# A change to a kernel

A Trainium2 kernel in raw Bass. Each change is traced through the code before it is run; then its result is given, and at the end why.

## The inputs

From the reference program:

~~~python
D_MODEL = 1024
BATCH = 1
SEQ = 2048
DEPTH = 1
DEC_BATCH = 8
DEC_SEQ = 4
PAST_LEN = 4096
PAGE_SIZE = 128
HEAD_DIM = 64
W_ATTN = D_MODEL // 2
N_HEADS_A = W_ATTN // HEAD_DIM
W_RG = D_MODEL - W_ATTN
N_RG_BLOCKS = 8
RG_BLOCK = W_RG // N_RG_BLOCKS
CONV_WIDTH = 4
RG_C = 8.0
Q_BLOCK = 128
N_GROUPS = 4
EXPERTS_PER_GROUP = 8
N_EXPERTS = N_GROUPS * EXPERTS_PER_GROUP
TOP_K = 2
D_EXPERT = D_MODEL // 2
EXPERT_BLOCK = 128
RMS_EPS = 1e-6
D_IN = 3 * W_ATTN + 2 * W_RG
SB_BIAS_NEAR = -2.0
SB_BIAS_FAR = -9.0
kernel_name = 'hymba_stickbreak_rglru_hmoe_step'
~~~

The reference program's inputs, by name, type and shape:

~~~text
x_prompt: float32 [1, 2048, 1024]
x_sample: float32 [8, 4, 1024]
cache_k: float32 [1, 320, 128, 8, 64]
cache_v: float32 [1, 320, 128, 8, 64]
state_conv: float32 [1, 8, 3, 512]
state_h: float32 [1, 8, 512]
page_table: int32 [8, 32]
c_prompt: float32 [1, 1024]
c_sample: float32 [8, 1024]
w_ada: float32 [1, 1024, 6144]
b_ada: float32 [1, 6144]
norm_mix: float32 [1, 1024]
norm_ffn: float32 [1, 1024]
w_in: float32 [1, 1024, 2560]
sb_bias: float32 [1, 8]
norm_attn: float32 [1, 8, 64]
conv_w: float32 [1, 4, 512]
conv_b: float32 [1, 512]
rg_wa: float32 [1, 8, 64, 64]
rg_ba: float32 [1, 512]
rg_wx: float32 [1, 8, 64, 64]
rg_bx: float32 [1, 512]
rg_lambda: float32 [1, 512]
norm_rg: float32 [1, 512]
w_out: float32 [1, 1024, 1024]
w_group: float32 [1, 1024, 4]
b_group: float32 [1, 4]
w_router: float32 [1, 1024, 32]
b_router: float32 [1, 32]
w1: float32 [1, 32, 1024, 512]
w3: float32 [1, 32, 1024, 512]
w2: float32 [1, 32, 512, 1024]
final_norm: float32 [1024]
~~~

## The kernel

This version passes the check below. Parts that the changes do not touch are left out, as marked.

~~~python
import math
from contextlib import ExitStack
import numpy as np
import concourse.bass as bass
from concourse import mybir
F32 = mybir.dt.float32
BF16 = mybir.dt.bfloat16
I32 = mybir.dt.int32
U32 = mybir.dt.uint32
ALU = mybir.AluOpType
ACT = mybir.ActivationFunctionType
AX_X = mybir.AxisListType.X
P = 128
D = 1024
KC = D // P
SEQ = 2048
BS, TS = 8, 4
NS = BS * TS
NTOK = SEQ + NS
PAST, PAGE = 4096, 128
NPAGES = PAST // PAGE
NPHYS = 320
H, DH = 8, 64
WA = H * DH
# ... lines 25 to 28 left out
NG, EPG = 4, 8
NE = NG * EPG
DE = D // 2
EC = DE // P
STRIPS = 2
G = P // STRIPS
XW = D // STRIPS
# ... lines 36 to 41 left out
GRP = 512
NGRP = SEQ // GRP
TPG = GRP // P
NT = SEQ // P
NTL = NT + 1
SCALE = float(DH) ** -0.5
# ... lines 48 to 56 left out
WCOL = {"q": 0, "k": WA, "v": 2 * WA, "xr": 3 * WA, "yb": 3 * WA + WR}
def ds(start, size):
    return bass.ds(start, size)
# ... lines 60 to 64 left out
    def sb(self, name, shape, dt=F32):
        return self.stack.enter_context(self.nc.sbuf_tensor(name, shape, dt))
    def ps(self, name, shape, dt=F32):
        return self.stack.enter_context(self.nc.psum_tensor(name, shape, dt))
# ... lines 69 to 98 left out
        s_xs, s_sqs, s_rss, s_xns, s_xTs = (k.sem(f"p1_{n}") for n in ("xs", "sqs", "rss", "xns", "xTs"))
# ... lines 100 to 214 left out
                dve.tensor_scalar(keep["nbiasP"][:, :], keep["biasP"][:, :], -1.0, None, ALU.mult)
# ... lines 216 to 287 left out
        bank = [k.ps(f"bank{i}", [P, 512]) for i in range(8)]
# ... lines 289 to 308 left out
        rows = lambda name: io[name][0, 0].rearrange("(g j p) h d -> g p j (h d)", j=TPG, p=P)
        cols = lambda ap: ap.rearrange("(f p) (g t) -> g p f t", p=P, t=GRP)
# ... lines 311 to 422 left out
                    def values(first, last):
                        for j in range(first, last):
                            wait_made(act, f"v{j}", g)
                            act.activation(v_st[:, j, :], bank[JOB[f"v{j}"] % 8][:, :], ACT.Copy).then_inc(act_out, 1)
# ... lines 427 to 513 left out
def sample_projection_phase(nc, io, keep, sems):
    with ExitStack() as stack:
# ... lines 516 to 530 left out
        ps = {n: k.ps(f"ps3_{n}", [P, 512]) for n in ("pj", "pv", "pT", "g", "rms", "mod0", "mod1")}
# ... lines 532 to 544 left out
        with nc.Block() as block:
# ... lines 546 to 565 left out
            def _(pool):
                b_ada = io["b_ada"]
                for group in range(2):
                    for b in range(4):
                        at = 2 * D + 2 * D * group + 512 * b
# ... lines 571 to 576 left out
            def _(act):
# ... lines 578 to 582 left out
                for f in range(FC):
                    act.activation(ra[:, f, :], ps["g"][:, f * NS:f * NS + NS], ACT.Sigmoid, bias=vcol("rg_ba", f))
                    at = (FC + f) * NS
# ... lines 586 to 600 left out
            def _(pe):
# ... lines 602 to 622 left out
                for n in range(2):
                    for f in range(FC):
                        at = (n * FC + f) * NS
# ... lines 626 to 639 left out
            def _(dve):
# ... lines 641 to 667 left out
                for pair in range(H // 2):
                    for half in range(2):
                        rows = slice(64 * half, 64 * half + 64)
# ... lines 671 to 701 left out
                dve.tensor_copy(conv_l[:, :, 0:BS * (CONV - 1)].rearrange("p f (b j) -> p f b j", b=BS), ext[:, :, :, TS:]).then_inc(s["last"], 1)
# ... lines 703 to 715 left out
def attention_phase(nc, io, keep):
    PAIRS, TPAIRS, PPI = H // 2, NT // 2, 20
    ITEMS = [(pair, tp, c) for pair in range(PAIRS) for tp in range(TPAIRS) for c in range(tp // 2, -1, -1)]
    M = len(ITEMS)
    N = 4 * M
    PPC = 4
    CH = PPC * PAGE
    NY = PAST // CH
    NU = 2 * NY
    FIRST, WINDOW, TICKS = 3, 19, N + 8
    def place(n):
        return divmod(n - FIRST, WINDOW) if n >= FIRST else (-1, 0)
    EVENTS = []
# ... lines 729 to 744 left out
    EVENT = {name: e for e, (name, _) in enumerate(EVENTS)}
    with ExitStack() as stack:
        k = Kit(nc, stack)
        shared = keep["w13_0"][:, :, :, :].rearrange("p c a n -> p (c a n)")
        kT = [shared[:, SEQ * i:SEQ * i + SEQ] for i in range(2)]
        qT = [shared[:, SEQ * (2 + i):SEQ * (2 + i) + SEQ] for i in range(2)]
        vv = [k.sb(f"vv{i}", [P, NT, P]) for i in range(2)]
        mask, identb = k.sb("mask", [P, P], BF16), k.sb("identb", [P, P], BF16)
        zeros = k.sb("zeros", [P, D // 2])
        take = [k.sb(f"take{i}", [P, GRP]) for i in range(4)]
        leave = [k.sb(f"leave{i}", [P, GRP]) for i in range(4)]
        left = [k.sb(f"left{i}", [P, GRP + 1]) for i in range(4)]
# ... lines 757 to 763 stand in the diff
        s_wT, wT_n = k.sb("s_wT", [P, PPC, P]), k.sb("n_wT", [4 * TS, P])
        wide_n, strip = k.sb("n_wide", [P, 4, TS]), k.sb("strip", [P, 4])
        v_new = k.sb("v_new", [4 * TS, WA])
        bias, nbias = k.sb("s_bias", [P, 1]), k.sb("s_nbias", [P, 1])
        gain = k.sb("s_gain", [P, DH])
        tok, low = k.sb("tok", [TS, P], BF16), k.sb("low", [TS, TS], BF16)
        band, own = k.sb("band", [P, 4, H]), k.sb("own", [P, H])
# ... lines 771 to 778 stand in the diff
            k.sem(f"p4_{n}") for n in ("set", "z", "lv", "tk", "in", "sc", "w", "t", "cd", "ca", "pv", "o", "fill"))
        s_kq = [k.sem(f"p4_kq{i}") for i in range(2)]
        s_v = [k.sem(f"p4_v{i}") for i in range(2)]
        s_pg, s_small, s_vn, s_band, s_nb, s_sw, s_nw, s_spv, s_nv, s_so, s_os, s_rs, s_on = (
            k.sem(f"p5_{n}") for n in ("pg", "small", "vn", "band", "nb", "sw", "nw", "spv", "nv", "so", "os", "rs", "on"))
        s_kp = [k.sem(f"p5_k{i}") for i in range(2)]
        s_vp = [k.sem(f"p5_v{i}") for i in range(2)]
        ident, oT = keep["ident"], keep["oT"]
        cache = {name: io[name][0].rearrange("n p h d -> n p (h d)") for name in ("cache_k", "cache_v")}
        def item(n):
            pair, tp, c = ITEMS[n // 4]
            tile, par = n % 4 // 2, n % 2
            t = 2 * tp + tile
            return pair, t, c, par, (P * (t % TPG + 1) if c == t // TPG else GRP)
        def turned(eng, *name):
            eng.wait_ge(s_t, EVENT[name] + 1)
        def copied(eng, *name):
            e = EVENT[name]
# ... lines 797 to 803 stand in the diff
                number = eng.value_load(pages[0:1, first + i:first + i + 1], min_val=0, max_val=NPHYS - 1)
                eng.dma_start(dst[:, i, :], cache[which][ds(number, 1)].rearrange("a p n -> (a p) n")).then_inc(sem, 16)
        with nc.Block() as block:
            @block.sync
            def _(sp):
                def load(pair):
                    i, rows = pair % 2, slice(P * pair, P * pair + P)
                    if pair >= 2:
                        sp.wait_ge(s_z, 4 * PPI * (pair - 1))
                    sp.dma_start(qT[i], io["qT_d"][rows, :]).then_inc(s_kq[i], 16)
                    sp.dma_start(kT[i], io["kT_d"][rows, :]).then_inc(s_kq[i], 16)
                    if pair >= 2:
                        sp.wait_ge(s_pv, PPI * (pair - 1))
                    sp.dma_start(vv[i][:, :, :], io["v_prompt"][0, 0].rearrange("(t p) h d -> p t (h d)", p=P)[:, :, rows]).then_inc(s_v[i], 16)
# ... lines 818 to 828 left out
                for j in range(4):
                    at = slice(32 * j, 32 * j + 32)
# ... lines 831 to 853 left out
            def _(pool):
# ... lines 855 to 873 left out
                pool.affine_select(out=band[:, :, :], in_=band[:, :, :], compare_op=ALU.is_ge, fill=0.0, base=TS - 1,
# ... lines 875 to 886 stand in the diff
                    _, t, c, par, cols = item(n)
                    m = n // 4
                    turned(act, "turn", n)
                    if m >= 2:
                        act.wait_ge(s_pv, m - 1)
                    act.activation(wT[m % 2][par][:, 0:cols // P, t % 2, :], bank("turn", n)[:, 0:cols].rearrange("p (j q) -> p j q", q=P),
                                   ACT.Copy).then_inc(s_ca, 1)
                def k_turn(u, p):
                    turned(act, "k_turn", u, p)
                    if u:
                        turned(act, "scores", u - 1)
                    act.activation(kTs[p // FC][:, p % FC, :], bank("k_turn", u, p)[:, :], ACT.Copy).then_inc(s_ca, 1)
# ... lines 899 to 905 stand in the diff
                    if u:
                        turned(act, "w_turn", u - 1)
                    z = bank("scores", u)
                    act.activation(s_leave[:, :], z[:, :], ACT.Sigmoid, scale=-SCALE, bias=nbias[:, 0:1])
                    act.activation(s_take[:, :], z[:, :], ACT.Sigmoid, scale=SCALE, bias=bias[:, 0:1]).then_inc(s_ca, 1)
                def new_scores(hb):
# ... lines 912 to 918 left out
                    act.activation(take_n[:, :], z[:, 0:TS], ACT.Sigmoid, scale=SCALE, bias=bias[:, 0:1]).then_inc(s_ca, 1)
                def normalise(hb):
# ... lines 921 to 923 left out
                    act.activation(ssq[:, 0:1], ssq[:, 0:1], ACT.Sqrt, bias=keep["eps"][:, 0:1]).then_inc(s_rs, 1)
                def outputs(m):
                    pair, tp, c = ITEMS[m]
                    if c == 0:
# ... lines 928 to 944 stand in the diff
                        turn(n - 3)
                    u, p = place(n - 1)
                    if p == 2 and 1 <= u <= NU:
                        w_turn(u - 1)
                    if p < 4 * FC and p not in (3, 7, 11) and 0 <= u < NU:
                        k_turn(u, p)
                    if p == 16 and u in (0, NY):
                        new_scores(u // NY)
                    if p == 17 and 0 <= u < NU:
# ... lines 954 to 959 stand in the diff
            def _(dve):
                def first(n):
                    _, t, c, _, cols = item(n)
                    if n >= 4:
                        dve.wait_ge(s_w, n - 3)
                    if c == t // TPG:
                        dve.memset(left[n % 4][:, cols:cols + 1], 1.0).then_inc(s_in, 1)
                    else:
                        dve.tensor_copy(left[n % 4][:, GRP:], left[n % 4][:, 0:1]).then_inc(s_in, 1)
                def weights(n):
                    cols = item(n)[4]
                    dve.wait_ge(s_tk, n + 1)
                    dve.wait_ge(s_sc, n + 1)
                    dve.tensor_tensor(take[n % 4][:, 0:cols], take[n % 4][:, 0:cols], left[n % 4][:, 1:cols + 1], ALU.mult).then_inc(s_w, 1)
                def turn(n):
                    _, t, c, par, cols = item(n)
                    m = n // 4
                    turned(dve, "turn", n)
                    if m >= 2:
                        dve.wait_ge(s_pv, m - 1)
                    dve.tensor_copy(wT[m % 2][par][:, 0:cols // P, t % 2, :],
                                    bank("turn", n)[:, 0:cols].rearrange("p (j q) -> p j q", q=P)).then_inc(s_cd, 1)
                def k_turn(u, p):
                    turned(dve, "k_turn", u, p)
                    if u:
                        turned(dve, "scores", u - 1)
                    dve.tensor_copy(kTs[p // FC][:, p % FC, :], bank("k_turn", u, p)[:, :]).then_inc(s_cd, 1)
                def new_turn(hb):
                    turned(dve, "new_turn", hb)
                    if hb:
                        dve.wait_ge(s_nv, hb)
                    dve.tensor_copy(wT_n[:, :], bank("new_turn", hb)[0:4 * TS, 0:P]).then_inc(s_cd, 1)
                def new_scan(hb):
                    copied(dve, "new_scores", hb)
                    dve.tensor_tensor_scan(left_n[:, 0:TS][:, ::-1], leave_n[:, ::-1], leave_n[:, ::-1], left_n[:, TS:],
                                           ALU.mult, ALU.bypass)
                    dve.drain()
                    dve.tensor_tensor(take_n[:, :], take_n[:, :], left_n[:, 1:], ALU.mult)
                    dve.tensor_copy(s_left[:, 0:1], left_n[:, 0:1])
                    dve.drain()
                    dve.tensor_tensor(wide_n[:, :, :], strip[:, :].unsqueeze(2).to_broadcast([P, 4, TS]),
                                      take_n[:, :].unsqueeze(1).to_broadcast([P, 4, TS]), ALU.mult).then_inc(s_nw, 1)
                def scan(u):
                    if u:
                        dve.wait_ge(s_sw, u)
                    dve.tensor_copy(s_left[:, CH:], s_left[:, 0:1])
                    dve.drain()
                    copied(dve, "scores", u)
                    dve.tensor_tensor_scan(s_left[:, 0:CH][:, ::-1], s_leave[:, ::-1], s_leave[:, ::-1], s_left[:, CH:],
                                           ALU.mult, ALU.bypass)
# ... lines 1010 to 1016 stand in the diff
                    dve.tensor_reduce(o_row[:, :], o_all[:, :, :].rearrange("p h d -> p d h"), AX_X, ALU.add).then_inc(s_os, 1)
                def scaled(hb):
                    dve.wait_ge(s_rs, hb + 1)
                    dve.reciprocal(ssq[:, 1:2], ssq[:, 0:1])
                    dve.drain()
                    dve.scalar_tensor_tensor(out=o_row[:, :], in0=o_row[:, :], scalar=ssq[:, 1:2], in1=gain[:, :],
                                             op0=ALU.mult, op1=ALU.mult).then_inc(s_on, 1)
                def out(hb):
                    turned(dve, "out", hb)
                    src = bank("out", hb)[0:DH, 0:P].rearrange("d (j f two q) -> d two f j q", j=4, f=FC, two=2)
                    for par in range(2):
                        dst = keep["oT_new"][64 * par:64 * par + 64, :, :].rearrange("d f (b t) -> d f b t", b=BS)
                        last = dve.tensor_copy(dst[:, :, 4 * hb:4 * hb + 4, :], src[:, par])
                    last.then_inc(s_cd, 1)
# ... lines 1031 to 1036 stand in the diff
                        dve.wait_ge(s_in, n + 1)
                        dve.tensor_tensor_scan(left[n % 4][:, 0:cols][:, ::-1], leave[n % 4][:, 0:cols][:, ::-1], leave[n % 4][:, 0:cols][:, ::-1],
                                               left[n % 4][:, cols:cols + 1], ALU.mult, ALU.bypass).then_inc(s_sc, 1)
                    if n == 1:
                        dve.wait_ge(s_small, 16 * 8)
                        dve.wait_ge(s_band, 1)
                        dve.tensor_scalar(nbias[:, :], bias[:, :], -1.0, None, ALU.mult).then_inc(s_nb, 1)
                        dve.tensor_reduce(own[:, :], band[:, :, :].rearrange("p j h -> p h j"), AX_X, ALU.add)
                        dve.tensor_reduce(strip[:, :], band[:, :, :], AX_X, ALU.add)
# ... lines 1046 to 1078 stand in the diff
                    t = 2 * tp + tile
                    diagonal = c == tp // 2
# ... lines 1081 to 1097 stand in the diff
                    to = free("turn", n)
# ... lines 1099 to 1123 stand in the diff
                    if f == 0:
                        pe.wait_ge(s_kp[g % 2], 64 * (g // 2) + 64)
                    to = free("k_turn", u, p)
                    for i in range(PPC):
                        mm = pe.transpose(to[:, i * P:i * P + P], kp[g % 2][:, i, f * P:f * P + P], ident[:, :])
                    mm.then_inc(s_t, 1)
                def sample_scores(u):
# ... lines 1131 to 1134 left out
                    for f in range(FC):
                        for j in range(4):
                            mm = pe.matmul(z[32 * j:32 * j + 32, :], keep["q_blk"][:, 4 * hb + j, f, :], kTs[j][:, f, :],
                                           start=(f == 0), stop=(f == FC - 1), skip_group_check=True)
                    mm.then_inc(s_t, 1)
                def w_turn(u):
                    pe.wait_ge(s_sw, u + 1)
                    to = free("w_turn", u)
# ... lines 1143 to 1156 stand in the diff
                    for j in range(4):
                        b = 4 * hb + j
                        for f in range(FC):
                            pe.matmul(z[32 * j:32 * j + 32, 0:TS], keep["q_blk"][:, b, f, :], keep["kT_new"][:, f, TS * b:TS * b + TS],
                                      start=(f == 0), stop=False, skip_group_check=True)
                    if hb == 0:
                        pe.wait_ge(s_band, 1)
                    pe.matmul(z[:, 0:TS], tok[:, :], low[:, :], start=False, stop=True, skip_group_check=True).then_inc(s_t, 1)
                def new_turn(hb):
                    pe.wait_ge(s_nw, hb + 1)
                    pe.transpose(free("new_turn", hb)[0:4 * TS, 0:P], wide_n[:, :, :].rearrange("p j t -> p (j t)"), ident[:, :]).then_inc(s_t, 1)
                def new_values(hb):
# ... lines 1169 to 1172 left out
                    pe.matmul(sob[:, :], wT_n[:, :], v_new[:, :], start=True, stop=False, skip_group_check=True).then_inc(s_nv, 1)
                def out(hb):
# ... lines 1175 to 1185 stand in the diff
                    if p == 0 and u in (1, NY + 1):
                        new_turn(u // NY)
                    if p == 0 and u in (NY + 1, NU + 1):
                        out(u // NY - 1)
                    if p == 2 and 1 <= u <= NU:
                        w_turn(u - 1)
                    if p < 4 * FC and 0 <= u < NU:
                        k_turn(u, p)
                    if p == 16 and u in (0, NY):
# ... lines 1195 to 1208 stand in the diff
        w_out = k.sb("w_out", [P, KC, D])
        w_r = k.sb("w_r", [P, KC, RW])
# ... lines 1211 to 1217 left out
        x1 = [k.sb(f"x1_6{i}", [P, D]) for i in range(2)]
        xn = [k.sb(f"xn2_{i}", [P, D]) for i in range(3)]
        junk = k.sb("junk6", [P, D], BF16)
        ssq = [k.sb(f"ssq6{i}", [P, 2]) for i in range(2)]
        xT = k.sb("xT6", [P, KC, P])
        tri, onesb = k.sb("tri", [P, P], BF16), k.sb("onesb", [P, P], BF16)
        iota_i, iota = k.sb("iota_i", [P, NE], I32), k.sb("iota", [P, NE])
# ... lines 1225 to 1228 left out
        gf, vfa = k.sb("gf", [P, 1]), k.sb("vfa", [P, NTL, 2])
        hot4, sel, e8 = k.sb("hot4", [P, NG]), k.sb("sel", [P, NG, EPG]), k.sb("e8", [P, EPG])
        hot = [k.sb(f"hot{i}", [P, 2, NE]) for i in range(2)]
        both = k.sb("both", [P, NE], BF16)
        cnt, place, pick = k.sb("cnt", [P, NE]), k.sb("place", [P, NE]), k.sb("pick", [P, NE])
# ... lines 1234 to 1238 left out
        ex4, sexp, e1, den = (k.sb(n, s) for n, s in (("ex4", [P, NTL, NG]), ("sexp", [P, NTL]), ("e1", [P, NTL]), ("den", [P, NTL])))
        tb = k.ps("tb6", [P, 512])
        pb = [k.ps(f"pb6{i}", [P, 512]) for i in range(2)]
        xb = [k.ps(f"xb6{i}", [P, 512]) for i in range(2)]
# ... lines 1243 to 1249 stand in the diff
        ident, oT = keep["ident"], keep["oT"]
        gates = keep["gates"]
        rows = {P: keep["rowsP"], NS: keep["rowsS"]}
        R_GATE1, R_SHIFT2, R_SCALE2 = 0, 1, 2
# ... lines 1254 to 1256 left out
        size = [NS] + [P] * NT
        row0 = [SEQ] + [t * P for t in range(NT)]
        with nc.Block() as block:
            @block.sync
            def _(sp):
                sp.dma_start(nf_row[:, :], io["norm_ffn"].to_broadcast([P, D])).then_inc(s["small"], 16)
# ... lines 1263 to 1293 left out
            def _(pool):
                pool.dma_start(keep["rowsS"][:, :, :], io["mod_d"][1:, :].unsqueeze(1).to_broadcast([BS, TS, 4 * D])).then_inc(s["rows"], 16)
                pool.dma_start(keep["rowsP"][:, :, :], io["mod_d"][0:1, :].to_broadcast([P, 4 * D])).then_inc(s["rows"], 16)
                pool.memset(w_r[:, :, NG:8], 0.0).then_inc(s["set"], 1)
                pool.memset(b_r[:, NG:8], -3.0e38).then_inc(s["set"], 1)
                pool.iota(iota_i[:, :], pattern=[[1, NE]], base=0, channel_multiplier=0).then_inc(s["set"], 1)
# ... lines 1300 to 1310 left out
                pool.drain().then_inc(s["hd"], 1)
# ... lines 1312 to 1321 stand in the diff
                    pool.wait_ge(s["dst"], i + 1)
                    for j in range(2):
# ... lines 1324 to 1334 stand in the diff
            def _(act):
                def heads_squared(i):
                    t = i - 1
                    if t > 0:
                        act.wait_ge(s["oT"], t)
                    act.activation(o_sq[:, :, :], oT[:, :, t * P:t * P + P], ACT.Square, scale=1.0 / math.sqrt(DH)).then_inc(s["oh"], 1)
                def heads_rooted(i):
                    act.wait_ge(s["oT"], i)
                    if i > 1:
                        act.wait_ge(s["fe"], i - 1)
                    act.activation(o_rs[:, :, :], tb[:, :].rearrange("p (f n) -> p f n", f=FC), ACT.Sqrt, bias=keep["eps"][:, 0:1]).then_inc(s["or"], 1)
                def squared(i):
                    n = size[i]
                    act.wait_ge(s["x1"], i + 1)
                    act.activation(junk[0:n, :], x1[i % 2][0:n, :], ACT.Square, scale=1.0 / math.sqrt(D), accum_out=ssq[i % 2][0:n, 0:1])
                    act.drain()
                    act.activation(ssq[i % 2][0:n, 0:1], ssq[i % 2][0:n, 0:1], ACT.Sqrt, bias=keep["eps"][0:n, 0:1]).then_inc(s["xs"], 1)
                def rows_turned(i):
                    n = size[i]
                    act.wait_ge(s["xT"], i + 1)
                    if i > 0:
                        act.wait_ge(s["lg"], i)
                    for h in range(2):
                        last = act.activation(xT[:, 4 * h:4 * h + 4, 0:n], xb[h][:, 0:4 * n].rearrange("p (c n) -> p c n", c=4), ACT.Copy)
                    last.then_inc(s["xe"], 1)
                heads_squared(1)
# ... lines 1361 to 1370 stand in the diff
                act.activation(ex4[:, :, :], ex4[:, :, :], ACT.Exp)
                act.activation(e1[:, :], e1[:, :], ACT.Exp).then_inc(s["ge"], 1)
            @block.tensor
            def _(pe):
                def heads_summed(i):
                    pe.wait_ge(s["oh"], i)
                    pe.wait_ge(s["hd"], 1)
                    if i > 1:
                        pe.wait_ge(s["or"], i - 1)
                    pe.matmul(tb[:, :], heads[:, :], o_sq[:, :, :].rearrange("p f n -> p (f n)"), start=True, stop=True).then_inc(s["oT"], 1)
                def out_product(i, half):
                    n = size[i]
                    if i >= 1:
                        pe.wait_ge(s["fe"], i)
# ... lines 1385 to 1405 left out
                def logits(i):
                    n = size[i]
                    pe.wait_ge(s["xe"], i + 1)
# ... lines 1409 to 1422 left out
                    pe.matmul(cb[:, 64:64 + NE], onesb[0:n, :], both[0:n, :], start=True, stop=True).then_inc(s["cb"], 1)
# ... lines 1424 to 1435 stand in the diff
                        logits(r - 1)
            @block.vector
            def _(dve):
                def features(i):
# ... lines 1440 to 1443 left out
                    if i > 2:
                        dve.wait_ge(s["mm1"], i - 1)
                    a = VEC_ROWS["norm_attn"][0]
                    for f in range(FC):
                        last = dve.scalar_tensor_tensor(out=featT[i % 2][:, f, :], in0=oT[:, f, t * P:t * P + P], scalar=keep["vecT"][:, a + f:a + f + 1],
                                                        in1=o_rs[:, f, :], op0=ALU.mult, op1=ALU.mult)
                    last.then_inc(s["fe"], 1)
                def residual(i, half):
                    n = size[i]
                    cols = slice(half * 512, half * 512 + 512)
                    dve.wait_ge(s[f"mm{half}"], i + 1)
                    dve.tensor_tensor(t1[0:n, cols], pb[half][0:n, :], rows[n][0:n, R_GATE1, cols], ALU.mult).then_inc(s[f"ev{half}"], 1)
# ... lines 1456 to 1460 left out
                    if half == 1:
                        add.then_inc(s["x1"], 1)
                def normed(i):
                    n = size[i]
                    dve.wait_ge(s["xs"], i + 1)
                    dve.reciprocal(ssq[i % 2][0:n, 1:2], ssq[i % 2][0:n, 0:1])
                    dve.drain()
# ... lines 1468 to 1474 stand in the diff
                    h = hot[i % 2]
# ... lines 1476 to 1480 left out
                    dve.max_index(gi[p, :], m8a[p, i, :], lga[p, i, 0:8])
# ... lines 1482 to 1488 stand in the diff
                    dve.drain()
# ... lines 1490 to 1505 left out
                    dve.tensor_tensor(both[p, :], h[p, 0, :], h[p, 1, :], ALU.add).then_inc(s["both"], 1)
                def placed(i):
# ... lines 1508 to 1524 left out
                dve.wait_ge(s["rows"], 32)
                for n in (NS, P):
                    dve.scalar_tensor_tensor(out=rows[n][0:n, R_SCALE2, :], in0=rows[n][0:n, R_SCALE2, :], scalar=1.0, in1=nf_row[0:n, :],
                                             op0=ALU.add, op1=ALU.mult)
                dve.drain()
# ... lines 1530 to 1535 stand in the diff
                        chosen(r - 2)
                    if r + 1 < NTL:
# ... lines 1538 to 1545 stand in the diff
                dve.drain()
                dve.tensor_scalar(place[:, :], cnt[:, :], 1.0 / G, float(G - 1) / G - 0.5 + 1.0 / (2 * G), ALU.mult, ALU.add)
                dve.drain()
                dve.tensor_scalar(place[:, :], place[:, :], 1.0, None, ALU.max)
# ... lines 1550 to 1589 left out
def experts_phase(nc, io, keep, sems):
    SLOTS = 3
    with ExitStack() as stack:
# ... lines 1593 to 1595 left out
        xT = k.sb("xT7", [P, XW // P, P])
# ... lines 1597 to 1601 left out
        tb = [k.ps(f"tb7_{half}", [P, 512]) for half in range(2)]
# ... lines 1603 to 1611 left out
        def experts(eng, body, before=None):
# ... lines 1613 to 1621 left out
        with nc.Block() as block:
# ... lines 1623 to 1671 left out
            def _(act):
                def turned(n):
                    act.wait_ge(s["xT"], n + 2)
                    act.activation(xT[:, :, :], xb[:, :].rearrange("p (c n) -> p c n", n=P), ACT.Copy).then_inc(s["xe"], 1)
# ... lines 1676 to 1683 left out
            def _(pe):
                def turn(n):
                    pe.wait_ge(s["in"], 32 * n + 32)
                    for c in range(XW // P):
                        mm = pe.transpose(xb[:, c * P:c * P + P], x_in[:, c * P:c * P + P], ident[:, :])
                    mm.then_inc(s["xT"], 1)
                def hidden(i, half, chunks):
                    for c in chunks:
                        for q in range(STRIPS):
                            cols = slice(q * (DE // STRIPS) + half * P, q * (DE // STRIPS) + half * P + P)
# ... lines 1694 to 1699 left out
                def out(i, n, half):
                    pe.wait_ge(s["he"], 2 * n + half + 1)
                    for q in range(STRIPS):
                        for p in range(STRIPS):
                            mm = pe.matmul(yb[p * G:p * G + G, :], hT[:, half, q * G:q * G + G], w2[i][:, q * (EC // STRIPS) + half, p * XW:p * XW + XW],
                                           start=(half == 0 and q == 0), stop=(half == 1 and q == STRIPS - 1))
                    return mm
# ... lines 1707 to 1734 left out
                    def turned(half):
                        dve.wait_ge(s["hT"], 2 * n + half + 1)
                        dve.tensor_copy(hT[:, half, :], tb[half][:, 0:P]).then_inc(s["he"], 1)
# ... lines 1738 to 1751 left out
        x1 = [keep["x1_s"]] + [keep["x1_a" if t < 8 else "x1_b" if t < 12 else "x1_c"][:, t % 4 + 4 * (4 <= t < 8), :] for t in range(NT)]
# ... lines 1753 to 1759 left out
        rows = {P: keep["rowsP"], NS: keep["rowsS"]}
        dest_u, gates = keep["ydest_u"], keep["gates"]
        y_out = io["y_prompt"][0]
        size = [NS] + [P] * NT
# ... lines 1764 to 1853 left out
        keep = {
            "ident": k.sb("ident", [P, P]), "ones": k.sb("ones", [P, P]), "eps": k.sb("eps", [P, 1]),
            "vecT": k.sb("vecT", [P, NVEC]), "biasP": k.sb("biasP", [P, H]), "nbiasP": k.sb("nbiasP", [P, H]),
        }
# ... lines 1858 to 1883 left out
            keep["oT"] = Kit(nc, inner, clears=False).sb("oT", [P, FC, SEQ])
# ... lines 1885 to 1928 left out
~~~

## The check

Each version is built for the chip and then run in the instruction-level simulator with its race detector on. The run must end, and the outputs must be finite and agree with the reference within bounds. A version can fail by a data race, a semaphore race, a deadlock, NaN or inf, wrong values, a read of memory that it has not written, or a refusal by the build. The simulator fills memory that was never written with NaN and refuses most reads of bytes that still belong to an earlier tile. The race detector takes semaphore waits and drains, with what follows from them, as order. Queue order serves between TensorE's matmuls and transposes, except in the row-tile case below; on another engine it does not order a compute instruction's write after an earlier compute instruction's read, whatever the distance. It also counts as data races, when nothing orders them, two engines on one PSUM bank and 32-partition quadrant, reads included; two matmuls from different row tiles of one tiling mode into one bank and quadrant; and two Pool instructions in which different Q7 cores both read or both write the same 16 partitions, the cores being counted from each operand's start partition. A wait on an engine's compute instruction covers its earlier compute instructions. Most reads of SBUF or PSUM bytes last written under another tensor's name are refused, padding included.

## Change 1, to the kernel above

~~~diff
--- before.py
+++ after.py
@@ -757,7 +757,7 @@
         wT = [[k.sb(f"wT{i}{par}", [P, 4, 2, P]) for par in range(2)] for i in range(2)]
         pages = k.sb("pages", [1, BS * NPAGES], I32)
         kp = [k.sb(f"kp{i}", [P, PPC, WA]) for i in range(2)]
-        vp = [k.sb(f"vp{i}", [P, PPC, WA]) for i in range(2)]
+        vp = [k.sb(f"vp{i}", [P, 4, WA]) for i in range(2)]
         kTs = [keep["rows_mem"][j // 2][:, 2 * (j % 2):2 * (j % 2) + 2, :].rearrange("p a (b n) -> p (a b) n", n=CH) for j in range(4)]
         s_take, s_leave, s_left = k.sb("s_take", [P, CH]), k.sb("s_leave", [P, CH]), k.sb("s_left", [P, CH + 1])
         take_n, leave_n, left_n = k.sb("n_take", [P, TS]), k.sb("n_leave", [P, TS]), k.sb("n_left", [P, TS + 1])
@@ -771,8 +771,8 @@
         o_all = s_leave[:, :].rearrange("p (h d) -> p h d", h=H)
         o_row, o_sq = k.sb("o_row", [P, DH]), k.sb("o_sq", [P, DH])
         ssq = k.sb("s_ssq", [P, 2])
-        zb = [k.ps(f"zb{i}", [P, GRP]) for i in range(4)]
-        tb = [k.ps(f"tb{i}", [P, GRP]) for i in range(2)]
+        zb = [k.ps(f"zb{i}", [P, GRP]) for i in range(3)]
+        tb = [k.ps(f"tb{i}", [P, GRP]) for i in range(3)]
         ob = k.ps("ob", [P, 2, 2 * P])
         sob = k.ps("s_ob", [P, WA])
         s_set, s_z, s_lv, s_tk, s_in, s_sc, s_w, s_t, s_cd, s_ca, s_pv, s_o, s_fill = (
@@ -797,7 +797,7 @@
             engine = EVENTS[e][1]
             eng.wait_ge(s_ca if engine == "act" else s_cd, sum(other == engine for _, other in EVENTS[:e + 1]))
         def bank(*name):
-            return tb[EVENT[name] % 2]
+            return tb[EVENT[name] % 3]
         def page(eng, which, dst, sem, u, j):
             first = (4 * (u // NY) + j) * NPAGES + (NY - 1 - u % NY) * PPC
             for i in range(PPC):
@@ -875,12 +875,14 @@
                                    pattern=[[32, 4], [TS, H]], channel_multiplier=-1)
                 pool.drain().then_inc(s_band, 1)
                 pool.wait_ge(s_pg, 16)
-                for u in range(NU):
-                    for half in range(2):
-                        if u or half:
-                            pool.wait_ge(s_spv, 2 * u + half)
-                        for i in range(2):
-                            page(pool, "cache_v", vp[i], s_vp[i], u, 2 * half + i)
+                for g in range(PPC * NU):
+                    u, i = divmod(g, PPC)
+                    if g >= 2:
+                        pool.wait_ge(s_spv, g - 1)
+                    for j in range(4):
+                        at = (4 * (u // NY) + j) * NPAGES + (NY - 1 - u % NY) * PPC + i
+                        number = pool.value_load(pages[0:1, at:at + 1], min_val=0, max_val=NPHYS - 1)
+                        pool.dma_start(vp[g % 2][:, j, :], cache["cache_v"][ds(number, 1)].rearrange("a p n -> (a p) n")).then_inc(s_vp[g % 2], 16)
             @block.scalar
             def _(act):
                 def turn(n):
@@ -899,7 +901,7 @@
                 def w_turn(u):
                     turned(act, "w_turn", u)
                     if u:
-                        act.wait_ge(s_spv, 2 * u)
+                        act.wait_ge(s_spv, PPC * u)
                     act.activation(s_wT[:, :, :], bank("w_turn", u)[:, :].rearrange("p (i q) -> p i q", i=PPC), ACT.Copy).then_inc(s_ca, 1)
                 def scores(u):
                     turned(act, "scores", u)
@@ -928,17 +930,6 @@
                         act.wait_ge(s_pv, m + 1)
                         act.activation(oT[:, pair, 2 * P * tp:2 * P * tp + 2 * P], ob[:, (pair * TPAIRS + tp) % 2, :], ACT.Copy).then_inc(s_o, 1)
                 for n in range(TICKS + 1):
-                    if n < N:
-                        pair, _, _, par, cols = item(n)
-                        head = 2 * pair + par
-                        act.wait_ge(s_z, n + 1)
-                        if n >= 4:
-                            act.wait_ge(s_sc, n - 3)
-                            turned(act, "turn", n - 4)
-                        act.activation(leave[n % 4][:, 0:cols], zb[n % 4][:, 0:cols], ACT.Sigmoid, scale=-SCALE,
-                                       bias=keep["nbiasP"][:, head:head + 1]).then_inc(s_lv, 1)
-                        act.activation(take[n % 4][:, 0:cols], zb[n % 4][:, 0:cols], ACT.Sigmoid, scale=SCALE,
-                                       bias=keep["biasP"][:, head:head + 1]).then_inc(s_tk, 1)
                     if n % 4 == 2 and 8 <= n < N:
                         outputs(n // 4 - 2)
                     if 0 <= n - 3 < N and (n - 3) % 4:
@@ -954,6 +945,17 @@
                         scores(u)
                     if p == 15 and u in (NY, NU):
                         normalise(u // NY - 1)
+                    if n < N:
+                        pair, _, _, par, cols = item(n)
+                        head = 2 * pair + par
+                        act.wait_ge(s_z, n + 1)
+                        if n >= 4:
+                            act.wait_ge(s_sc, n - 3)
+                            turned(act, "turn", n - 4)
+                        act.activation(leave[n % 4][:, 0:cols], zb[n % 3][:, 0:cols], ACT.Sigmoid, scale=-SCALE,
+                                       bias=keep["nbiasP"][:, head:head + 1]).then_inc(s_lv, 1)
+                        act.activation(take[n % 4][:, 0:cols], zb[n % 3][:, 0:cols], ACT.Sigmoid, scale=SCALE,
+                                       bias=keep["biasP"][:, head:head + 1]).then_inc(s_tk, 1)
                 for m in (M - 2, M - 1):
                     outputs(m)
             @block.vector
@@ -1010,7 +1012,7 @@
                     dve.drain()
                     dve.tensor_tensor(s_take[:, :], s_take[:, :], s_left[:, 1:], ALU.mult).then_inc(s_sw, 1)
                 def gather(hb):
-                    dve.wait_ge(s_spv, 2 * NY * (hb + 1))
+                    dve.wait_ge(s_spv, PPC * NY * (hb + 1))
                     dve.tensor_tensor(o_all[:, :, :], sob[:, :].rearrange("p (h d) -> p h d", h=H),
                                       own[:, :].unsqueeze(2).to_broadcast([P, H, DH]), ALU.mult).then_inc(s_so, 1)
                     dve.drain()
@@ -1031,6 +1033,25 @@
                 dve.memset(left_n[:, TS:], 1.0)
                 first(0)
                 for n in range(TICKS + 1):
+                    if 0 <= n - 3 < N and (n - 3) % 4 == 0:
+                        turn(n - 3)
+                    u, p = place(n - 1)
+                    if p == 0 and u in (1, NY + 1):
+                        new_turn(u // NY)
+                    if p == 0 and u in (NY + 1, NU + 1):
+                        out(u // NY - 1)
+                    if p in (3, 7, 11) and 0 <= u < NU:
+                        k_turn(u, p)
+                    if 0 <= n - 1 < N:
+                        weights(n - 1)
+                    if p == 17 and u in (0, NY):
+                        new_scan(u // NY)
+                    if p == 18 and 0 <= u < NU:
+                        scan(u)
+                    if p == 14 and u in (NY, NU):
+                        gather(u // NY - 1)
+                    if p == 17 and u in (NY, NU):
+                        scaled(u // NY - 1)
                     if n < N:
                         _, t, c, _, cols = item(n)
                         dve.wait_ge(s_lv, n + 1)
@@ -1046,33 +1067,14 @@
                         dve.drain()
                     if n + 1 < N:
                         first(n + 1)
-                    if 0 <= n - 1 < N:
-                        weights(n - 1)
-                    if 0 <= n - 3 < N and (n - 3) % 4 == 0:
-                        turn(n - 3)
-                    u, p = place(n - 1)
-                    if p == 0 and u in (1, NY + 1):
-                        new_turn(u // NY)
-                    if p == 0 and u in (NY + 1, NU + 1):
-                        out(u // NY - 1)
-                    if p in (3, 7, 11) and 0 <= u < NU:
-                        k_turn(u, p)
-                    if p == 17 and u in (0, NY):
-                        new_scan(u // NY)
-                    if p == 18 and 0 <= u < NU:
-                        scan(u)
-                    if p == 14 and u in (NY, NU):
-                        gather(u // NY - 1)
-                    if p == 17 and u in (NY, NU):
-                        scaled(u // NY - 1)
                 dve.drain()
             @block.tensor
             def _(pe):
                 pe.wait_ge(s_set, 1)
                 def free(*name):
                     e = EVENT[name]
-                    if e >= 2:
-                        copied(pe, *EVENTS[e - 2][0])
+                    if e >= 3:
+                        copied(pe, *EVENTS[e - 3][0])
                     return bank(*name)
                 def scores(m, tile):
                     pair, tp, c = ITEMS[m]
@@ -1081,17 +1083,18 @@
                     cols = item(4 * m + 2 * tile)[4]
                     if m % PPI == 0 and tile == 0:
                         pe.wait_ge(s_kq[pair % 2], 32 * (pair // 2) + 32)
-                    if m:
-                        pe.wait_ge(s_tk, 4 * m + 2 * tile - 2)
+                    n = 4 * m + 2 * tile
+                    if n:
+                        pe.wait_ge(s_tk, n - 1)
                     for par in range(2):
                         half = slice(64 * par, 64 * par + 64)
-                        mm = pe.matmul(zb[2 * tile + par][:, 0:cols], qT[pair % 2][half, t * P:t * P + P], kT[pair % 2][half, c * GRP:c * GRP + cols],
+                        mm = pe.matmul(zb[(n + par) % 3][:, 0:cols], qT[pair % 2][half, t * P:t * P + P], kT[pair % 2][half, c * GRP:c * GRP + cols],
                                        start=True, stop=not diagonal)
                         if not diagonal:
                             mm.then_inc(s_z, 1)
                     if diagonal:
                         for par in range(2):
-                            pe.matmul(zb[2 * tile + par][:, cols - P:cols], identb[:, :], mask[:, :], start=False, stop=True).then_inc(s_z, 1)
+                            pe.matmul(zb[(n + par) % 3][:, cols - P:cols], identb[:, :], mask[:, :], start=False, stop=True).then_inc(s_z, 1)
                 def turn(n):
                     cols = item(n)[4]
                     pe.wait_ge(s_w, n + 1)
@@ -1099,25 +1102,28 @@
                     for j in range(cols // P):
                         mm = pe.transpose(to[:, j * P:j * P + P], take[n % 4][:, j * P:j * P + P], ident[:, :])
                     mm.then_inc(s_t, 1)
-                def values(m):
+                def values(m, j):
                     pair, tp, c = ITEMS[m]
                     firsts, last = c == tp // 2, c == 0
                     o = ob[:, (pair * TPAIRS + tp) % 2, :]
-                    if firsts:
-                        if pair * TPAIRS + tp >= 2:
-                            pe.wait_ge(s_o, pair * TPAIRS + tp - 1)
-                        if tp == 0:
-                            pe.wait_ge(s_v[pair % 2], 16 * (pair // 2) + 16)
-                    copied(pe, "turn", 4 * m)
-                    copied(pe, "turn", 4 * m + 3)
                     cols0, cols1 = item(4 * m)[4], item(4 * m + 2)[4]
-                    for j in range(cols1 // P):
-                        q0 = 0 if j * P < cols0 else P
-                        for par in range(2):
-                            mm = pe.matmul(o[64 * par:64 * par + 64, q0:2 * P], vv[pair % 2][:, c * TPG + j, 64 * par:64 * par + 64],
-                                           wT[m % 2][par][:, j, :, :].rearrange("p i q -> p (i q)")[:, q0:2 * P],
-                                           start=(firsts and j == 0), stop=(last and j == cols1 // P - 1), skip_group_check=True)
-                    mm.then_inc(s_pv, 1)
+                    if j * P >= cols1:
+                        return
+                    if j == 0:
+                        if firsts:
+                            if m:
+                                pe.wait_ge(s_o, pair * TPAIRS + tp)
+                            if tp == 0:
+                                pe.wait_ge(s_v[pair % 2], 16 * (pair // 2) + 16)
+                        copied(pe, "turn", 4 * m)
+                        copied(pe, "turn", 4 * m + 3)
+                    q0 = 0 if j * P < cols0 else P
+                    for par in range(2):
+                        mm = pe.matmul(o[64 * par:64 * par + 64, q0:2 * P], vv[pair % 2][:, c * TPG + j, 64 * par:64 * par + 64],
+                                       wT[m % 2][par][:, j, :, :].rearrange("p i q -> p (i q)")[:, q0:2 * P],
+                                       start=(firsts and j == 0), stop=(last and j == cols1 // P - 1), skip_group_check=True)
+                    if j == cols1 // P - 1:
+                        mm.then_inc(s_pv, 1)
                 def k_turn(u, p):
                     j, f = p // FC, p % FC
                     g = 4 * u + j
@@ -1143,14 +1149,14 @@
                     for i in range(PPC):
                         mm = pe.transpose(to[:, i * P:i * P + P], s_take[:, i * P:i * P + P], ident[:, :])
                     mm.then_inc(s_t, 1)
-                def sample_values(u, half):
-                    copied(pe, "w_turn", u)
-                    for i in range(2):
-                        pe.wait_ge(s_vp[i], 64 * (2 * u + half) + 64)
-                    for i in range(PPC):
-                        for j in (2 * half, 2 * half + 1):
-                            mm = pe.matmul(sob[32 * j:32 * j + 32, :], s_wT[:, i, 32 * j:32 * j + 32], vp[j % 2][:, i, :],
-                                           start=False, stop=False, skip_group_check=True)
+                def sample_values(u, i):
+                    g = PPC * u + i
+                    if i == 0:
+                        copied(pe, "w_turn", u)
+                    pe.wait_ge(s_vp[g % 2], 64 * (g // 2) + 64)
+                    for j in range(4):
+                        mm = pe.matmul(sob[32 * j:32 * j + 32, :], s_wT[:, i, 32 * j:32 * j + 32], vp[g % 2][:, j, :],
+                                       start=False, stop=False, skip_group_check=True)
                     mm.then_inc(s_spv, 1)
                 def new_scores(hb):
                     z = free("new_scores", hb)
@@ -1175,11 +1181,9 @@
                     pe.wait_ge(s_on, hb + 1)
                     pe.transpose(free("out", hb)[0:DH, 0:P], o_row[:, :], ident[:, :]).then_inc(s_t, 1)
                 scores(0, 0)
-                scores(0, 1)
                 for n in range(TICKS):
-                    m, q = n // 4, n % 4
-                    if m + 1 < M and q % 2:
-                        scores(m + 1, q // 2)
+                    if n % 2 and n + 1 < N:
+                        scores((n + 1) // 4, (n + 1) % 4 // 2)
                     if 2 <= n < N + 2:
                         turn(n - 2)
                     u, p = place(n)
@@ -1195,14 +1199,12 @@
                         new_scores(u // NY)
                     if p == 17 and 0 <= u < NU:
                         sample_scores(u)
-                    if q == 0 and 2 <= m < M + 2:
-                        values(m - 2)
+                    if 6 <= n < N + 6:
+                        values((n - 6) // 4, (n - 6) % 4)
                     if p == 3 and u in (1, NY + 1):
                         new_values(u // NY)
-                    if p == 5 and 1 <= u <= NU:
-                        sample_values(u - 1, 0)
-                    if p == 13 and 1 <= u <= NU:
-                        sample_values(u - 1, 1)
+                    if p in (4, 7, 10, 13) and 1 <= u <= NU:
+                        sample_values(u - 1, (p - 4) // 3)
 def router_phase(nc, io, keep):
     with ExitStack() as stack:
         k = Kit(nc, stack)
@@ -1243,7 +1245,7 @@
         lb, cb, mb = k.ps("lb6", [P, 512]), k.ps("cb6", [P, 512]), k.ps("mb6", [P, 512])
         s = {n: k.sem(f"p6_{n}") for n in (
             "w0", "w1", "wr", "small", "rows", "set", "cons",
-            "oh", "or", "oT", "fe", "hd", "mm0", "mm1", "ev0", "ev1", "x1", "xs", "t2", "xn", "xT", "xe",
+            "oh", "or", "oT", "fe", "hd", "mm0", "mm1", "ev0", "ev1", "x1", "xs", "xn", "xT", "xe",
             "lg", "lc", "both", "cb", "dst", "gd", "ge", "pre")}
         s_x, s_rg, s_st = ([k.sem(f"p6_{n}_{i}") for i in range(2)] for n in ("x", "rg", "st"))
         s_sc = [k.sem(f"p6_sc_{i}") for i in range(3)]
@@ -1312,10 +1314,6 @@
                 pool.affine_select(out=tri[:, :], in_=tri[:, :], compare_op=ALU.is_gt, fill=0.0, base=0,
                                    pattern=[[1, P]], channel_multiplier=-1)
                 pool.drain().then_inc(s["set"], 1)
-                def shifted(i):
-                    n = size[i]
-                    pool.wait_ge(s["t2"], i + 1)
-                    pool.tensor_tensor(xn[i % 3][0:n, :], xn[i % 3][0:n, :], rows[n][0:n, R_SHIFT2, :], ALU.add).then_inc(s["xn"], 1)
                 def scatter(i):
                     n = size[i]
                     pool.wait_ge(s["xn"], i + 1)
@@ -1324,11 +1322,8 @@
                         for half in range(2):
                             pool.indirect_dma_start(out=io[f"xs_d{half}"], out_offset=bass.IndirectOffsetOnAxis(ap=dest_u[0:n, i, j:j + 1], axis=0),
                                                     in_=xn[i % 3][0:n, half * 512:half * 512 + 512], in_offset=None).then_inc(s_sc[i % 3], 16)
-                for r in range(NTL + 2):
-                    if 1 <= r <= NTL:
-                        shifted(r - 1)
-                    if 0 <= r - 2 < NTL:
-                        scatter(r - 2)
+                for i in range(NTL):
+                    scatter(i)
                 for b in range(3):
                     pool.wait_ge(s_sc[b], 64 * len(range(b, NTL, 3)))
             @block.scalar
@@ -1361,10 +1356,10 @@
                 for r in range(NTL + 1):
                     if r + 1 < NTL and r > 0:
                         heads_squared(r + 1)
+                    if r + 1 < NTL:
+                        heads_rooted(r + 1)
                     if r >= 1:
                         rows_turned(r - 1)
-                    if r + 1 < NTL:
-                        heads_rooted(r + 1)
                     if r < NTL:
                         squared(r)
                 act.wait_ge(s["gd"], 1)
@@ -1424,12 +1419,12 @@
                 for r in range(NTL + 2):
                     if r < NTL:
                         out_product(r, 0)
+                    if r + 1 < NTL:
+                        heads_summed(r + 1)
                     if 1 <= r <= NTL:
                         turn_rows(r - 1)
                     if r >= 2:
                         prefix(r - 2)
-                    if r + 1 < NTL:
-                        heads_summed(r + 1)
                     if r < NTL:
                         out_product(r, 1)
                     if 1 <= r <= NTL:
@@ -1468,7 +1463,9 @@
                     if i >= 3:
                         dve.wait_ge(s_sc[i % 3], 64 * (i // 3))
                     dve.scalar_tensor_tensor(out=xn[i % 3][0:n, :], in0=x1[i % 2][0:n, :], scalar=ssq[i % 2][0:n, 1:2],
-                                             in1=rows[n][0:n, R_SCALE2, :], op0=ALU.mult, op1=ALU.mult).then_inc(s["t2"], 1)
+                                             in1=rows[n][0:n, R_SCALE2, :], op0=ALU.mult, op1=ALU.mult)
+                    dve.drain()
+                    dve.tensor_tensor(xn[i % 3][0:n, :], xn[i % 3][0:n, :], rows[n][0:n, R_SHIFT2, :], ALU.add).then_inc(s["xn"], 1)
                 def chosen(i):
                     n = size[i]
                     p = slice(0, n)
@@ -1482,7 +1479,7 @@
                     dve.drain()
                     dve.tensor_copy(gf[p, :], gi[p, 0:1])
                     dve.drain()
-                    dve.tensor_scalar(hot4[p, :], iota[p, 0:NG], gf[p, 0:1], None, ALU.is_equal)
+                    dve.tensor_tensor(hot4[p, :], iota[p, 0:NG], gf[p, 0:1].to_broadcast([n, NG]), ALU.is_equal)
                     dve.drain()
                     dve.tensor_tensor(sel[p, :, :], lga[p, i, 8:].rearrange("p (g e) -> p g e", g=NG),
                                       hot4[p, :].unsqueeze(2).to_broadcast([n, NG, EPG]), ALU.mult)
@@ -1530,6 +1527,8 @@
                 for r in range(NTL + 3):
                     if 1 <= r <= NTL:
                         residual(r - 1, 1)
+                    if 0 <= r - 3 < NTL:
+                        placed(r - 3)
                     if 1 <= r <= NTL:
                         normed(r - 1)
                     if 0 <= r - 2 < NTL:
@@ -1538,8 +1537,6 @@
                         features(r + 1)
                     if r < NTL:
                         residual(r, 0)
-                    if 0 <= r - 2 < NTL:
-                        placed(r - 2)
                 dve.tensor_tensor(cnt[:, :], cnt[:, :], ebase[:, :], ALU.subtract)
                 dve.memset(ones_row[:, :], 1.0)
                 dve.memset(den[:, 0:1], 0.0)
~~~

### Trace

1. The hunks in order.
 - `vp`: `[P, PPC, WA]` becomes `[P, 4, WA]`, the same bytes.
 - `zb` goes from 4 to 3 banks and `tb` from 2 to 3; `bank` uses `% 3`.
 - Pool loads V by page index (`g`), on `s_vp` and `s_spv`.
 - ACT `w_turn` waits `PPC * u`. The sigmoid block moves to the tick's end and reads `zb[n % 3]`.
 - DVE `gather` waits `PPC * NY * (hb + 1)`; its tick order changes.
 - PE: `free` looks back 3, `scores` indexes `(n + par) % 3`, `values(m, j)` is spread over four ticks, and `sample_values(u, i)` runs at p 4, 7, 10, 13.
 - Router: semaphore `t2` and Pool `shifted` go, and the add moves to DVE. ACT and PE move head steps, `hot4` becomes a `tensor_tensor`, and `placed` moves to `r - 3`.

2. PSUM space. 3 `zb` + 3 `tb` + `ob` (2·256·4 = 2048 bytes) + `sob` = 8 banks, which fits exactly.

3. Can scores overwrite an unread `zb` bank? Items n and n+1 use banks n%3 and (n+1)%3, last held by n-3 and n-2. `pe.wait_ge(s_tk, n - 1)` means that the take of item n-2 is done, and the leave before it on ACT. For n=2: banks 2 and 0, wait 1, item 0 read. For n=318: wait 317, item 316 read. A bank now alternates between row tiles 0-63 and 64-127, but ACT waited `s_z` for the old item, so the old matmul had completed. Closed.

4. Does the later sigmoid block deadlock? At odd PE tick n the items n+1 and n+2 need `s_tk >= n`, hence ACT tick n-1. ACT tick n-1 serves events of PE tick n-2, and its `turned("turn", n-5)` needs PE tick n-3. DVE `weights(n-1)` at tick n needs ACT tick n-1 and its own scan of the previous tick. PE `turn(n-2)` at tick n needs `s_w` n-1, which is DVE tick n-1. Every arrow goes back. Closed.

5. `tb` ring. The EVENTS list is left out but unchanged, and the order of event calls on PE is unchanged. On ACT and DVE the calls that increment `s_ca` and `s_cd` keep their relative order: `weights` and the main scan increment neither. `free` waits for e-3, the last holder of e%3.
 The crowded tick is u=9, p=0, n=174: turn(172), new_turn(1), out(0), k_turn. The k_turn waits for the copy of turn(172), on DVE since 172%4=0. DVE tick 175 begins with it and needs `s_pv >= 42`; values(41) ends by PE tick 173. No cycle results. new_turn needs `s_nw` 2 from p=17 of window 8, and out needs `s_on` from `scaled` there.

6. `values(m, j)` runs at tick 4m+6+j. At j=0 it needs turn 4m+3, turned at PE tick 4m+5 and copied at ACT tick 4m+6. Could a new group write `ob` while ACT reads it? Both halves share one bank. The wait is `s_o >= pair*TPAIRS+tp`, the count of all earlier outputs, so the previous read has ended. outputs(m-1) is at ACT tick 4m+6 and needs `s_pv >= m`, done by PE tick 4m+5; no deadlock. For m=0 there is none to wait for.
 `start` comes only at j=0 of a first chunk, on a closed bank. Short chunks return early, and `mm.then_inc(s_pv, 1)` fires at j = cols1/P-1 once. M=80, N=320: values(79, 3) is at tick 325, below TICKS 328.

7. `wT` reuse. Copies for m+2 wait `s_pv >= m+1`. PE turns item 4m+8 at tick 4m+10, and values(m) ends at 4m+9. Closed.

8. V pages. g=0 and 1 go without a wait; g=2 waits `s_spv >= 1`; g=63 waits 62. Slot g%2 was read by g-2, which makes the count g-1. Four DMAs add 64, and PE waits 64·(g//2)+64, with g=63 giving 2048. Increments of g+2 come only after PE has used g, so no other increment meets that wait. The `at` formula equals `page`'s `first + i`, and the matmul reads `vp[g % 2][:, j, :]`, batch j, page i. The first, u=0, comes at window 1 p=4, after new_values at p=3 opened `sob`. The four outputs lie in four quadrants.

9. `s_spv` counts. `w_turn(u)` needs 4u, reached at p=13 of window u, before window u+1 p=2. `gather(0)` needs 32: sample_values(7, 3) at window 8 p=13 makes 32. `gather(1)` needs 64, reached at window 16, n=320, below TICKS. `out(1)` is at n=326.

10. DVE reorder in attention. `first(n+1)` waits `s_w >= n-2`, so weights(n-3) has read `left[(n+1)%4]`. `weights(n-1)` waits `s_sc >= n`, from the previous tick's scan. `new_scan` still precedes `scan`, with drains inside. Closed.

11. Router `xn`. STT writes it, `dve.drain()` follows, then the in-place add increments `xn`. The Trainium skill (VectorE page) says that the per-op flush does not make a same-engine read-after-write safe; this explicit drain does order it. `rows` are behind `dve.wait_ge(s["rows"], 32)`. Slot reuse waits 64·(i//3) on `s_sc`: four scatters of 16 each. That scatter waited `dst`, hence PE's prefix and its earlier turn. No printed line still uses `t2`.

12. Does placed(r-3) starve normed? normed(i) at r=i+1 needs scatter(i-3), which needs placed(i-3), run at r=i. PE prefix(r-2) needs chosen(r-2), in DVE r, after placed(r-3), so `cb` is read before it is rewritten. Single scratch keeps the alternation chosen(i), placed(i), chosen(i+1). NTL=17: placed(16) is at r=19, inside `range(NTL + 3)`. The `both` increment and the `cb` wait order chosen before placed; placed's body is left out.

13. Head steps. PE heads_summed(r+1) needs ACT heads_squared(r+1), behind squared(r-1), which needs DVE residual(r-1, 1), fed by PE iteration r-1. heads_rooted(r+1) needs that product and features(r), from DVE r-1. rows_turned(r-1) needs PE turn_rows, from normed(r-1) at DVE r, whose `xs` comes from ACT r-1. No cycle.

14. `hot4`: `gf[p, 0:1].to_broadcast([n, NG])` is an fp32 SBUF input on the same partitions, with a drain before it. Legal, and the same comparison.

15. Weighing. No fault stands. The riskiest new access is the rotated `zb` write with alternating row tiles, closed by `pe.wait_ge(s_tk, n - 1)`; next is `ob`'s early reopening, closed by the `s_o` wait. The forecast is a pass, with remaining doubt on left-out bodies.

Verdict before the run: it passes the check (chance of passing: 86 in 100).

### Result

The version passed the check. It also gave the right result on a Trainium2 chip.

## Why change 1 passed

A near version failed with a data race:

~~~text
PsumBankConflict: PSUM bank conflict (core 0): PE WRITE(ob) and the earlier Activation READ(ob) both use PSUM bank 6, partitions 0-31, and nothing orders them: the earlier instruction is Activation instruction #237 and engine PE is only synchronized with Activation instructions through #233.
Prior Instruction I-10126 : ACT Activation wait:S[p4_pv]>=1 out=[dt.float32@oT_set:[[8192, 128], [1, 256]]] in=[dt.float32@ob_set:[[512, 128], [1, 256]], 0, 1, 0] func=ActivationFunctionType.Copy  update:S[p4_o]++1
[cut]
~~~

From that version to this one:

~~~diff
--- before.py
+++ after.py
@@ -931,4 +931,6 @@
                         act.activation(oT[:, pair, 2 * P * tp:2 * P * tp + 2 * P], ob[:, (pair * TPAIRS + tp) % 2, :], ACT.Copy).then_inc(s_o, 1)
                 for n in range(TICKS + 1):
+                    if n % 4 == 2 and 8 <= n < N:
+                        outputs(n // 4 - 2)
                     if 0 <= n - 3 < N and (n - 3) % 4:
                         turn(n - 3)
@@ -955,6 +957,4 @@
                         act.activation(take[n % 4][:, 0:cols], zb[n % 3][:, 0:cols], ACT.Sigmoid, scale=SCALE,
                                        bias=keep["biasP"][:, head:head + 1]).then_inc(s_tk, 1)
-                    if n % 4 == 2 and 8 <= n < N:
-                        outputs(n // 4 - 2)
                 for m in (M - 2, M - 1):
                     outputs(m)
@@ -1112,6 +1112,6 @@
                     if j == 0:
                         if firsts:
-                            if pair * TPAIRS + tp >= 2:
-                                pe.wait_ge(s_o, pair * TPAIRS + tp - 1)
+                            if m:
+                                pe.wait_ge(s_o, pair * TPAIRS + tp)
                             if tp == 0:
                                 pe.wait_ge(s_v[pair % 2], 16 * (pair // 2) + 16)
~~~

The easiest place to break is `ob`. Both halves, 2·256·4 = 2048 bytes, fill one bank, so the checker, like the PSUM page, forbids a PE write to one half while ACT reads the other.

Spreading `values` lets `values(1, 0)` start at PE tick 10, the tick of ACT's `outputs(0)`. The new wait `pe.wait_ge(s_o, pair * TPAIRS + tp)` demands every earlier output. A second line of order remains: `outputs(m-1)` stands before ACT's `turn(4m+3)` in tick 4m+6, and `copied(pe, "turn", 4 * m + 3)` covers what precedes that copy.

The near version lost both. Its wait began only at group 2, and `outputs` stood after the copies and sigmoids. Its message names the read with `S[p4_pv]>=1`, which is `outputs(0)`, #237, while PE is synchronized through #233. That fits the printed order of tick 10: turn(7) as #233, k_turn(0, 6), leave, take, then the output. The PE write is likely `values(1, 0)`, since the message gives no id for it.

The kernel before the change had the weaker `s_o` wait, but `outputs` stood ahead of the copy that PE awaited, so the copy covered it. With `values` spread, neither protection was run alone.

The trace in hindsight. The forecast was right. Step 6 decided it: it saw that both halves share one bank, that the `s_o` wait counts all earlier outputs, and that `outputs(m-1)` needs only values finished by PE tick 4m+5, so the stronger wait makes no cycle. It did not name the second cover through `copied(pe, "turn", 4 * m + 3)`. Steps 5, 11 and 12 leaned on left-out lines: the EVENTS body, any further use of `t2`, and the body of `placed`. The pass settles those doubts for the checker, and the chip run gave the right result.

To carry over. When PE work on a PSUM bank is issued earlier or another engine's read of it is moved, check per bank, not per half, that a wait covers the last read, including waits that covered it only through a later instruction on the reading engine.
